# A change to a kernel

A Trainium2 kernel in Tile. Each change is traced through the code before it is run; then its result is given, and at the end why.

## The inputs

From the reference program:

~~~python
D_MODEL = 1024
BATCH = 1
SEQ = 1024
DEPTH = 1
DEC_BATCH = 1
DEC_SEQ = 32
PAST_LEN = 1024
CHUNK = 64
D_ATT = D_MODEL // 2
D_SSM = D_MODEL // 2
D_MIX = D_ATT + D_SSM
N_HEADS = D_ATT // 64
HEAD_DIM = 64
SSM_GROUP = 16
N_SSM_GROUPS = D_SSM // SSM_GROUP
STATE_DIM = 64
Q_BLOCK = 128
EPS = 1e-6
D_IN = 4 * D_ATT + 2 * D_SSM
kernel_name = 'hymba_s5_stickbreaking_stream_step'
~~~

The reference program's inputs, by name, type and shape:

~~~text
x_prompt: float32 [1, 1024, 1024]
x_sample: float32 [1, 32, 1024]
cache_k: float32 [1, 1, 1024, 8, 64]
cache_v: float32 [1, 1, 1024, 8, 64]
state_ssm_re: float32 [1, 1, 32, 64]
state_ssm_im: float32 [1, 1, 32, 64]
ln_g: float32 [1, 1024]
w_in: float32 [1, 1024, 3072]
ssm_a_re: float32 [1, 32, 64]
ssm_a_im: float32 [1, 32, 64]
ssm_log_dt: float32 [1, 32]
ssm_b_re: float32 [1, 32, 64, 16]
ssm_b_im: float32 [1, 32, 64, 16]
ssm_c_re: float32 [1, 32, 16, 64]
ssm_c_im: float32 [1, 32, 16, 64]
ssm_d: float32 [1, 512]
w_glu: float32 [1, 512, 512]
b_glu: float32 [1, 512]
g_att: float32 [1, 512]
g_ssm: float32 [1, 512]
w_out: float32 [1, 1024, 1024]
final_g: float32 [1024]
~~~

## The kernel

This version passes the check below. Parts that the changes do not touch are left out, as marked.

~~~python
import math
from contextlib import ExitStack
import concourse.bass as bass
import concourse.tile as tile
from concourse import mybir
from concourse._compat import with_exitstack
F32 = mybir.dt.float32
F32R = mybir.dt.float32r
BF = mybir.dt.bfloat16
I32 = mybir.dt.int32
AF = mybir.ActivationFunctionType
OP = mybir.AluOpType
D = 1024
TP = 1024
TS = 32
T = TP + TS
H = 8
KT = D // 128
EPS = 1e-6
TC = [(0, 256), (256, 384), (640, 416)]
NM = 416
NCH = 133
# ... lines 23 to 28 stand in the diff
PREP = [('w', 1, slice(0, 1, None)), ('x', 1), ('w', 0, slice(1, 3, None)), ('w', 1, slice(1, 3, None)), ('x', 2), ('n', 0), ('p', 3), ('x', 3), ('n', 1), ('w', 0, slice(3, 5, None)), ('p', 3), ('x', 4), ('n', 2), ('w', 1, slice(3, 5, None)), ('p', 4), ('x', 5), ('n', 3), ('w', 0, slice(5, 8, None)), ('p', 5), ('x', 6), ('n', 4), ('w', 1, slice(5, 8, None)), ('x', 7), ('n', 5), ('l', 4), ('l', 5), ('p', 60), ('n', 6), ('n', 7)]
BACK = 1000.0
PST = 34
TMB = 2
WDVE = 8
OY = 2000.0
OZ = 3000.0
PUT = 1
SL = 0.0
MAGIC = 12582912.0
TURN = 6.2831845
NEG = -1e30
CW = 1057
RATIO = (2.15, 1.2, 1.35, 0.9, 1.8, 0.7, 1.55, 0.95)
LAG = 2
GRP = 1
NWT = 4
HB = 0.0
MORE = {274: 2000, 268: -500, 119: -1000, 144: -500, 150: 1000, 206: -1500, 322: 500, 329: -1000, 17: 2000, 15: -500, 151: 1500, 131: 500, 125: -1500, 209: 1000, 118: -1000, 114: 1000, 112: 500, 190: -1500, 194: 500}
GPW = (128, 256, 384, 512, 640, 896, 1024)
ST = 2
DY = 1800.0
WY = 500.0
WSTEP = {(1, 1): 0, (2, 1): 256, (2, 5): 512}
DEC = [(2, 1, 3), (3, 0, 1)]
EARLY = (0,)
LATE = ()
ORDER = [f"{n}{m}" for n in "us" for m in range(4)] + [f"g{p}" for p in EARLY] + ["q0", "k0", "v0"] + [f"g{p}" for p in LATE]
for _p in range(1, 5):
    ORDER += ["v1"] if _p == 1 else []
    ORDER += [] if _p - 1 in EARLY + LATE else [f"g{_p - 1}"]
    ORDER += [f"v{_p}"] if 1 < _p < 4 else []
    ORDER += [f"q{_p}", f"k{_p}"] if _p < 4 else []
class Clock:
    NAMES = {"tensor": "PE", "vector": "DVE", "scalar": "ACT", "gpsimd": "POOL", "sync": "SP"}
    def __init__(self, nc):
        self.nc, self.t, self.w, self.a = nc, dict.fromkeys(self.NAMES.values(), 0.0), {}, {}
        self.free, self.bufs, self.size = {}, {}, {}
        self.dma, self.lock = 0.0, (0.0, 0.0)
        self.psum = set()
        for n, e in self.NAMES.items():
            setattr(self, n, Timed(self, getattr(nc, n), e))
    def cost(self, e, f, n, out, ins, args):
        if e == "PE":
            if f == "transpose":
                return 109.0
            if ins[1].dtype == F32:
                return max(1.77 * n, 100.0)
            return 0.4414 * n + 6
        if e == "ACT":
            return 180 + 0.83 * n
        if f == "memset":
            return 80 + 0.9 * n
        if e == "POOL":
            return 2000.0 if OP.pow in args else 180 + 1.8 * n
        if f == "tensor_tensor_scan":
            return 80 + 2.09 * n
        if f in ("tensor_scalar", "tensor_copy"):
            return 90 + 0.55 * n
        return (150 if f == "scalar_tensor_tensor" else 80) + 1.04 * n
    @staticmethod
    def span(a):
        row, at = divmod(a.offset, a.ap[0][0]) if a.ap[0][0] else (0, a.offset)
        lo = hi = at
        for st, c in a.ap[1:]:
            lo, hi = lo + min(0, st * (c - 1)), hi + max(0, st * (c - 1))
        return a.tensor.name, lo, hi + 1, row, row + a.ap[0][1]
    @staticmethod
    def last(d, n, lo, hi, r0, r1):
        return max((x[4] for x in d.get(n, ()) if x[0] < hi and lo < x[1] and x[2] < r1 and r0 < x[3]), default=0.0)
    @staticmethod
    def note(d, n, lo, hi, r0, r1, t):
        d[n] = [x for x in d.get(n, ()) if not (lo <= x[0] and x[1] <= hi and r0 <= x[2] and x[3] <= r1
                                                and x[4] <= t)] + [(lo, hi, r0, r1, t)]
    def run(self, e, f, args, kw):
        aps = [a for a in list(args) + list(kw.values()) if hasattr(a, "tensor")]
        out, ins = aps[0], aps[1:]
        size = lambda a: math.prod(c for _, c in a.ap[1:])
        o, i = self.span(out), [self.span(a) for a in ins]
        start = max([self.t[e]] + [self.last(self.w, *a) for a in i])
# ... lines 109 to 148 left out
class TimedPools:
# ... lines 150 to 153 left out
    def tile_pool(self, name, bufs=1, **kw):
# ... lines 155 to 157 left out
        self.clock, self.pool, self.name, self.bufs = clock, pool, name, bufs
# ... lines 159 to 163 left out
    def tile(self, shape, dtype, name, tag=None, bufs=None, **kw):
        t = self.pool.tile(shape, dtype, name=name, **({} if tag is None else {"tag": tag}),
                           **({} if bufs is None else {"bufs": bufs}), **kw)
        self.clock.buffer((self.name, tag or name), bufs or self.bufs, t.tensor.name if hasattr(t, "tensor") else t.name)
        return t
# ... lines 169 to 180 left out
def hymba_step(ctx, tc, xT, xn, w_in, ln_g, kcT, vc, w_glu, b_glu, w_out, g_att, g_ssm, final_g,
# ... lines 182 to 185 left out
    const = ctx.enter_context(tc.tile_pool(name="const", bufs=1))
    big = ctx.enter_context(tc.tile_pool(name="big", bufs=1))
    wst = ctx.enter_context(tc.tile_pool(name="wst", bufs=2))
    dram = ctx.enter_context(tc.tile_pool(name="dram", bufs=1, space=bass.MemoryType.DRAM))
    psum = ctx.enter_context(tc.tile_pool(name="psum", bufs=1, space=bass.MemoryType.PSUM))
    ctx.enter_context(tc.manual_schedule())
    def pt(tag, n):
        return psum.tile([128, 512], F32, name=tag, tag=tag, bufs=n)
    def p_pj():
        return pt("pj", 2)
    def p_z():
        return pt("z", 2)
    def p_tr():
        return pt("tr", 2)
    def p_pv():
        return pt("pv", 2)
    def act(out, in_, f=AF.Copy, **kw):
        nc.scalar.activation(out, in_, f, **kw)
    def tt(out, a, b, op, eng=None):
        (eng or nc.vector).tensor_tensor(out, a, b, op)
    def ts(out, a, s1, s2, o1, o2=None, eng=None):
        if o2 is None:
            (eng or nc.vector).tensor_scalar(out, a, s1, None, o1)
        else:
            (eng or nc.vector).tensor_scalar(out, a, s1, s2, o1, o2)
    lng = const.tile([128, KT], F32, name="lng")
    xh = big.tile([128, KT, T], F32R, name="xh")
    xl = big.tile([128, KT, T], F32R, name="xl")
    raw_t, hi_t, lo_t = {}, {}, {}
    NWC = 24
    def w_load(ci):
        r = wst.tile([128, KT // 2, 128], F32, name="w_raw")
        nc.scalar.dma_start(r, w_in[ci // 2][:, KT // 2 * (ci % 2):KT // 2 * (ci % 2 + 1)])
        raw_t[ci] = r
    def w_split(ci, eng=None):
        if ci % 2 == 0:
            hi_t[ci // 2] = wst.tile([128, KT, 128], F32R, name="w_hi")
            lo_t[ci // 2] = wst.tile([128, KT, 128], F32R, name="w_lo")
        c = slice(KT // 2 * (ci % 2), KT // 2 * (ci % 2 + 1))
        h, l = hi_t[ci // 2][:, c], lo_t[ci // 2][:, c]
        act(h, raw_t[ci])
        tt(l, raw_t.pop(ci), h, OP.subtract, eng or nc.gpsimd)
    U0, GS0 = 0, 4
    V, QK, GA = [[ORDER.index(f"{a}{p}") for p in range(4)] for a in ("v", "q", "g")]
    ident = const.tile([128, 128], F32, name="ident")
    identb = const.tile([128, 128], BF, name="identb")
    maskb = const.tile([128, 160], BF, name="maskb")
    ones = const.tile([128, 1], F32, name="ones")
    nc.vector.memset(ones, 1.0)
    mhalf = const.tile([128, 1], F32, name="mhalf")
    nc.vector.memset(mhalf, -0.5)
    gatt = const.tile([128, 4], F32, name="gatt")
    gssm = const.tile([128, 4], F32, name="gssm")
    bglu = const.tile([128, 4], F32, name="bglu")
    rsA = const.tile([128, 9], F32, name="rsA")
    rsS = const.tile([128, 9], F32, name="rsS")
    Q = {}
    def open_pair0():
        p0 = ctx.enter_context(tc.tile_pool(name="p0", bufs=1))
        Q["A"] = p0.tile([128, TP], F32R, name="qA")
        Q["K"] = p0.tile([128, TP], F32R, name="kA")
        qB[0] = p0.tile([128, TP], F32R, name="qB0")
        kB[0] = p0.tile([128, TP], F32R, name="kB0")
        Q["KL"] = p0.tile([128, TP], F32R, name="kLA")
        kL[0] = p0.tile([128, TP], F32R, name="kL0")
        nc.gpsimd.memset(Q["KL"][64:128].bitcast(F32), 0.0)
        nc.gpsimd.memset(kL[0][0:64].bitcast(F32), 0.0)
        vS[0] = p0.tile([128, 8, 128], F32, name="vS0")
        Q["BD"] = p0.tile([128, 4, 64], F32, name="BD")
        nc.gpsimd.memset(Q["BD"], 0.0)
        Q["KS"] = p0.tile([128, 4, TS], F32, name="KS")
        Q["p"] = p0
    qB, kB, kL, vS = {}, {}, {}, {}
    kvst = ctx.enter_context(tc.tile_pool(name="kvst", bufs=2))
    ssm_d = dram.tile([128, 4, T], F32, name="ssm_d")
    att_d = dram.tile([128, 4, T], F32, name="att_d")
    gs_d = dram.tile([128, 4, T], F32, name="gs_d")
    tga_d = dram.tile([128, 4, T], F32, name="tga_d")
    yp_d = dram.tile([T, D], F32, name="yp_d")
    vs_d = dram.tile([TS, 4, 128], F32, name="vs_d")
    def rsqrt(out, src, inv_n, t1, t2):
        g = nc.gpsimd
        ts(t1, src, inv_n, EPS, OP.mult, OP.add, g)
        tt(out, t1, mhalf[:t1.shape[0]].to_broadcast(list(t1.shape)), OP.pow, g)
        tt(t2, out, out, OP.mult, g)
# ... lines 271 to 287 stand in the diff
    sa = s2a.enter_context(tc.tile_pool(name="sa", bufs=1))
    pin = sa.tile([128, 3, 16], F32, name="pin")
    mds = [dram.tile([256, 128], F32, name=f"md{i}") for i in range(2)]
    zz = sa.tile([128, 128], F32, name="zz", tag="WT")
    nc.vector.memset(zz, 0.0)
    xTr = xT.rearrange("(k p) t -> p k t", p=128)
    rsx = const.tile([128, T], F32, name="rsx")
    xin = tc.tile_pool(name="xin", bufs=1, side="right")
    xp = xin.__enter__()
    def x_split(k, c=slice(0, T)):
        act(xh[:, k, c], xr[k][:, c], scale=lng[:, k:k + 1])
        nc.vector.scalar_tensor_tensor(xl[:, k, c], xr[k][:, c], lng[:, k:k + 1], xh[:, k, c], OP.mult, OP.subtract)
    def x_load(b):
        m, c = blk(b)
        xq[b] = xp.tile([128, D], F32, name="xq", tag=f"xr{b % KT}")
        nc.sync.dma_start(xq[b][:m], xn[c])
    def x_sq(b):
        m, _ = blk(b)
        nc.scalar.activation(xq[b][:m], xq[b][:m], AF.Square, accum_out=rst[:m, 1, b:b + 1])
    xq = {}
    rsc = const.tile([128, 9], F32, name="rsc")
    rst = const.tile([128, 2, 9], F32, name="rst")
    def x_rs():
        for b in range(9):
            if b == 1:
                x_load(8)
            yield at(xq[b], lead=300.0)
            x_sq(b)
        rsqrt(rsc, rst[:, 1], 1.0 / D, rst[:, 0], rst[:, 1])
        yield at(rsc)
        for i, (t0, n) in enumerate(TC):
            pb = p_tr()
            for b in range(t0 // 128, (t0 + n + 127) // 128):
                m, c = blk(b)
                nc.tensor.matmul(pb[:, c.start - t0:c.stop - t0], rsc[:m, b:b + 1].to_broadcast([m, 128]),
                                 ident[:m, :m], start=True, stop=True)
            act(rsx[:, t0:t0 + n], pb[:, :n])
            done.add(f"rs{i}")
            yield 3 if i == 0 else 1
    def blk(b):
        return min(128, T - 128 * b), slice(128 * b, min(T, 128 * b + 128))
    w01 = [ss.tile([128, KT, 128], F32, name="w01", tag="U", bufs=2) for _ in range(2)]
    def w01_load(c, k, eng=None):
        (eng or nc.sync).dma_start(w01[c][:, k], w_in[c][:, k])
    def w01_split(c, k):
        act(hi_t[c][:, k], w01[c][:, k])
        tt(lo_t[c][:, k], w01[c][:, k], hi_t[c][:, k], OP.subtract)
    P = sa.tile([128, 24, 16], F32, name="P")
    PW = sa.tile([128, 2, 16, 9], F32, name="PW")
    n_p = [0]
    def pv():
        n_p[0] += 1
        return P[:, n_p[0] - 1]
    def stt(out, a, sc, b_, o1, o2):
        nc.vector.scalar_tensor_tensor(out, a, sc, b_, o1, o2)
    def exp_(out, x, t1, t2):
        ts(t1, x, 1.4426950408889634, MAGIC, OP.mult, OP.add)
        yield
        ts(t1, t1, MAGIC, -126.0, OP.subtract, OP.max)
        yield
        ts(t1, t1, 127.0, None, OP.min)
        yield
        stt(t2, t1, -0.693359375, x, OP.mult, OP.add)
        yield
        stt(t2, t1, 2.12194440e-4, t2, OP.mult, OP.add)
        yield
        ts(out, t2, 1.0 / 5040, None, OP.mult)
        yield
        for i in range(6, 0, -1):
            stt(out, out, 1.0 / math.factorial(i), t2, OP.add, OP.mult)
            yield
        ts(t1, t1, 127.0, 8388608.0, OP.add, OP.mult)
        yield
        ki = sa.tile([128, 16], I32, name="ki")
        nc.vector.tensor_copy(ki, t1)
        yield
        stt(out, out, 1.0, ki.bitcast(F32), OP.add, OP.mult)
        yield
    m8, ph, pl, p8 = pv(), pv(), pv(), pv()
    are, aim, ldt = pin[:, 0], pin[:, 1], pin[:, 2]
    dt, mag, ang, fr, fi, w1, w2, w3, phi, den, x1, x2, sn, cs_, ar1 = [pv() for _ in range(15)]
# ... lines 369 to 405 left out
    def some(n):
        for _ in range(n):
            next(pa, None)
    xr = [xp.tile([128, T], F32, name=f"xr{k}") for k in range(KT)]
# ... lines 410 to 413 left out
    act(rsx[:, 0:1], ones)
    warm = p_tr()
    for _ in range(WARM):
        nc.tensor.matmul(warm[:, :128], zz, zz, start=True, stop=True)
    nc.sync.dma_start(lng, ln_g)
    first = slice(0, TC[0][1]), slice(TC[0][1], T)
    nc.sync.dma_start(xr[0][:, first[0]], xTr[:, 0, first[0]])
    w01_load(0, slice(0, 1))
# ... lines 422 to 435 left out
    nc.sync.dma_start(gssm, g_ssm)
# ... lines 437 to 443 left out
    nc.vector.memset(rst[:, 1], 1.0)
    w01_split(0, slice(0, 1))
# ... lines 446 to 460 left out
    tasks, done = [], set()
    now = [0]
    def spawn(g):
        tasks.append([0, g])
    def tick():
        now[0] += 1
        for t in list(tasks):
            while True:
                w = t[0]
                if (w not in done) if isinstance(w, str) else (w() > nc.now()) if callable(w) else (w > now[0]):
# ... lines 471 to 477 left out
    def at(*aps, lead=0.0):
        return lambda: nc.ready(*aps) - lead
# ... lines 480 to 495 left out
    def proj(ci, evac, bank=p_pj, step=None):
        wh, wl = hi_t.pop(ci), lo_t.pop(ci)
        for i, (t0, n) in enumerate(TC):
# ... lines 499 to 513 left out
    def proj_first(evacs, banks):
        ps = [[b() for _ in TC] for b in banks]
        wait = 0
        for c, k in [(0, k) for k in range(LEAD)] + [(c, k - LEAD * c) for k in range(LEAD, KT) for c in range(2)] + \
# ... lines 518 to 522 left out
            for n_, (i, f) in enumerate(mms):
                t0, n = TC[i]
# ... lines 525 to 530 left out
                if c and k == KT - 2 and f < 2:
                    w_split(4 + f, nc.vector)
                    done.add(f'w{f}')
                    if f:
                        w_load(6)
            if k == KT - 1:
                for i, (t0, n) in enumerate(TC):
# ... lines 538 to 540 left out
    def put(dst, src):
        later.append([PUT, lambda: nc.sync.dma_start(dst, src)])
    def scaled(i, t0, n, ps, st):
        o = st.tile([128, NM], F32, name="kv_out")
# ... lines 545 to 549 left out
    def split_q(p, st):
        def evac(i, t0, n, ps):
            m = min(n, TP - t0)
            c = slice(t0, t0 + m)
# ... lines 554 to 559 left out
            if m < n:
                for hh in range(2):
                    r = slice(64 * hh, 64 * hh + 64)
                    act(Q["BD"][r, p, 32 * hh:32 * hh + 32], qo[r, m:n])
        return evac
    def split_k(p, st):
        def evac(i, t0, n, ps):
            m = min(n, TP - t0)
            c = slice(t0, t0 + m)
            ko = scaled(i, t0, n, ps, st)
            put(kT_out[p * 128:(p + 1) * 128, t0:t0 + n], ko[:, :n])
# ... lines 571 to 580 left out
    def split_v(p, st):
        def evac(i, t0, n, ps):
            vo = scaled(i, t0, n, ps, st)
            put(vT_out[p * 128:(p + 1) * 128, t0:t0 + n], vo[:, :n])
            def fin():
                m = min(n, TP - t0)
                nb = m // 128
                pp = p_tr()
                for b in range(nb):
                    nc.tensor.transpose(pp[:, b * 128:(b + 1) * 128], vo[:, b * 128:(b + 1) * 128], ident)
                if m < n:
                    nc.tensor.transpose(pp[0:TS, nb * 128:(nb + 1) * 128], vo[:, m:n], ident)
                b0 = t0 // 128
                act(vS[p % 2][:, b0:b0 + nb], pp[:, :nb * 128].rearrange("p (b c) -> p b c", b=nb))
                if m < n:
                    e = pp[0:TS, nb * 128:(nb + 1) * 128]
                    vn = st.tile([128, NM], F32, name="kv_out")
                    act(vn[0:TS, 0:128], e)
                    put(vs_d[:, p], vn[0:TS, 0:128])
            later.append([5, fin])
        return evac
    def silu(i, t0, n, ps, st, dst):
        zo = scaled(i, t0, n, ps, st)
        sg = st.tile([128, NM], F32, name="kv_out")
        act(sg[:, :n], zo[:, :n], AF.Sigmoid)
        tt(sg[:, :n], sg[:, :n], zo[:, :n], OP.mult)
        put(dst[:, t0:t0 + n], sg[:, :n])
# ... lines 608 to 611 left out
    def drain(g):
        for _ in g:
            pass
    with ExitStack() as s1:
        Y1 = {}
        def open_y1():
# ... lines 618 to 620 left out
            y1 = s1.enter_context(tc.tile_pool(name="y1", bufs=1, side="right"))
            Y1["y"] = y1.tile([128, 4, T], F32, name="y_nat")
            Y1["p"] = y1
            done.add("open")
        gp = nc.gpsimd
# ... lines 626 to 639 left out
        def cm(*a):
            for _ in cms(*a):
# ... lines 642 to 676 left out
        def params_d():
# ... lines 678 to 691 left out
            for _ in cms(bb[:, 0], bb[:, 1], bm[:, 0], bm[:, 1], frb, fib, tb):
                yield dve()
            done.add("pd")
        M = {m: {} for m in range(4)}
        RT = sa.tile([128, 2, 16, NK], F32, name="RT")
        def angles():
# ... lines 698 to 718 left out
            done.add("pb")
            yield 2
            params_c()
            done.add("pc")
# ... lines 723 to 728 left out
        def s_tables(m):
            z = M[m]
            g = slice(4 * m, 4 * m + 4)
            yield from after("T", m - 1)
# ... lines 733 to 752 left out
            for _ in cmw(W.rearrange("p r q j c -> p (r q) j c"), two(Pm, 0, slice(0, 8)),
                         two(Pm, 2, slice(0, 8)), three(Bm), t):
                pass
            z.update(cb=cb, W=W, Pm=Pm, cv=cv)
            yield at(cb, cv)
            ts(cb[:, 1], cb[:, 1], -1.0, None, OP.mult, None, gp)
            ts(cv[:, 1], cv[:, 1], -1.0, None, OP.mult, None, gp)
            gp.tensor_copy(cv[:, 2], cv[:, 0])
            done.add(f"W{m}")
        def s_tables2(m):
            z = M[m]
            g = slice(4 * m, 4 * m + 4)
# ... lines 765 to 777 left out
            gp.memset(dec[:, :, 0:1], 0.0)
            gp.memset(dec[:, :, 129:130], 0.0)
# ... lines 780 to 788 left out
            done.add(f"rot{m}")
# ... lines 790 to 793 left out
            for _ in cmw(V.rearrange("p r q j c -> p (r q) j c"), two(Pm, 0, slice(1, 9)),
                         two(Pm, 3, slice(1, 9)), three(cv), t):
                pass
            done.add(f"V{m}")
        def s_mats(m):
# ... lines 799 to 801 left out
            yield at(W, cb)
            yield from after("B", m - 1)
            WT = sa.tile([128, 2, 4, 128], F32, name="WT")
            for r in range(2):
                pp = p_tr()
                for a in range(4):
                    nc.tensor.transpose(pp[:, a * 128:(a + 1) * 128],
                                        W[:, r, a].rearrange("p j c -> p (j c)"), ident)
                act(WT[:, r], pp.rearrange("p (a b) -> p a b", a=4))
# ... lines 811 to 822 left out
            rr = slice(96, 128)
# ... lines 824 to 827 left out
            yield at(Ms, lead=300.0)
            nc.sync.dma_start(md[0:128], Ms.rearrange("p c g -> p (c g)"))
            z["WT"] = WT
            done.add(f"T{m}")
            yield from after("Y", m - TMB)
            yield "open"
            Tm = Y1["p"].tile([128, 8, 128], F32, name="Tm", bufs=TMB)
            yield at(md[0:128], lead=500.0)
# ... lines 836 to 838 left out
            done.add(f"M{m}")
        def u_store(m, uj):
            yield at(uj, lead=300.0)
            UD[m] = dram.tile([8, 128, NCH], F32, name="ud", bufs=4)
            nc.sync.dma_start(UD[m].rearrange("j p n -> p j n"), uj)
            done.add(f"u{m}")
        def u_raw(m):
            uj = ss.tile([128, 8, NCH], F32, name="uj", bufs=2)
            def scale(i, t0, n):
                yield f"rs{i}"
# ... lines 849 to 852 left out
            def evac(i, t0, n, ps):
# ... lines 854 to 857 left out
                spawn(scale(i, t0, n))
            return evac
        def parts(t0, n):
            mm = min(n, TP - t0)
            return [(slice(c, c + (e - a) // 8), slice(a, e), slice(t0 + a, t0 + e))
# ... lines 863 to 865 left out
        def u_evac(m):
            uj = None
            def evac(i, t0, n, ps):
# ... lines 869 to 874 left out
                if i == 2:
                    spawn(u_store(m, uj))
            return evac
        UD = {}
        def u_load(m):
            yield f"u{m}"
            yield from after("Y", m - 2)
            yield at(UD[m], lead=500.0)
# ... lines 883 to 885 left out
            done.add(f"U{m}")
        def s_states(m):
            z = M[m]
            yield f"U{m}"
            yield f"T{m}"
            yield from after("Y", m - 2)
            U, WT = z["U"], z["WT"]
            yield at(U, WT)
            yield "open"
            b = Y1["p"].tile([128, 2, 4, NB], F32, name="bst", bufs=2)
# ... lines 896 to 904 left out
            done.add(f"B{m}")
# ... lines 906 to 908 left out
            n1 = slice(1, NB)
            gp.memset(E[:, :, :, 0:1], 0.0)
# ... lines 911 to 913 left out
            for _ in cmr(E[..., n1], rot[..., n1], b[..., n1], t[..., n1], True):
# ... lines 915 to 922 left out
            for _ in cmr(b, rot, E, t):
                yield dve()
            z["S"] = b
            done.add(f"S{m}")
            yield at(b, lead=500.0)
# ... lines 928 to 930 left out
        def s_out(m):
            z = M[m]
            yield f"S{m}"
            yield f"V{m}"
            yield f"M{m}"
            U, Tm, V, S = z["U"], z["Tm"], z["V"], z["S"]
            yield at(U, Tm, S, V, lead=SL)
            Tg = Tm.rearrange("p i (c g) -> p (i c) g", g=8)
            Y = ss.tile([128, 8, NCH], F32, name="Y")
            Yv = Y.rearrange("p (a h) n -> p h a n", h=2)
            for a0 in (0, 2):
                py = [p_z(), p_z()]
                for a in (a0, a0 + 1):
                    o = [py[g2][:, (a - a0) * NCH:(a - a0 + 1) * NCH] for g2 in range(2)]
                    for g2 in range(2):
                        nc.tensor.matmul(o[g2], Tg[:, :, 2 * a + g2], U[:, 2 * a + g2], start=True, stop=False)
                    for g2 in range(2):
                        r = slice(64 * g2, 64 * g2 + 64)
                        for ri in range(2):
                            nc.tensor.matmul(o[g2], V[r, ri, a].rearrange("p i c -> p (i c)"),
                                             S[r, ri, a, 0:NCH], start=False, stop=(ri == 1))
                for g2 in range(2):
                    act(Yv[:, g2, a0:a0 + 2], py[g2][:, :2 * NCH].rearrange("p (g n) -> p g n", g=2),
                        AF.Gelu_apprx_tanh)
                yield 1
            yd = dram.tile([128, 8, NCH], F32, name="yd", bufs=2)
            yield at(Y, lead=300.0)
            nc.sync.dma_start(yd, Y)
            yield at(yd, lead=500.0)
            yj = ss.tile([128, 8, NCH], F32, name="yj", tag="uj", bufs=2)
            nc.sync.dma_start(yj, yd.rearrange("(i c) g n -> (c g) i n", c=16))
            done.add(f"Y{m}")
            yield at(yj, lead=200.0)
            act(Y1["y"][:, m, 0:TP].rearrange("p (n i) -> p i n", i=8), yj[:, ::-1, 0:128])
            act(Y1["y"][:, m, TP:T].rearrange("p (n i) -> p i n", i=8), yj[:, ::-1, 129:133])
            done.add(f"y{m}")
        def gs_evac(m):
            def evac(i, t0, n, ps):
                put(gs_d[:, m, t0:t0 + n], scaled(i, t0, n, ps, kvst)[:, :n])
            return evac
        ev = {}
        def at_step(slot, k, f, *a):
            ev.setdefault((slot, k), []).append((f, a))
        def slot(i, g):
            for k, _ in enumerate(g):
                tick()
                for f, a in ev.pop((i + k // 24, k % 24), []):
                    f(*a)
            assert not [e for e in ev if e[0] == i], ev
        at_step(RSS // 24, RSS % 24, spawn, x_rs())
        at_step(PST // 24, PST % 24, spawn, angles())
        at_step(PST // 24, PST % 24, spawn, params_d())
        done.add("pa")
        at_step(2, 14, open_y1)
        at_step(0, 23, spawn, s_tables(0))
        for m in range(4):
            at_step(1, 0, spawn, u_load(m))
            at_step(1, 0, spawn, s_mats(m))
            if m < 3:
                at_step(1, 0, spawn, s_tables(m + 1))
            at_step(1, 0, spawn, s_out(m))
            at_step(1, 1, spawn, s_states(m))
            at_step(1, 1, spawn, s_tables2(m))
        def glu_weights():
            for f in ("V3", "T3", "B3"):
                yield f
            s2a.close()
            gw = s1.enter_context(tc.tile_pool(name="gw", bufs=1, side="right"))
            G["h"] = gw.tile([128, 4, 512], F32R, name="wgh")
            G["l"] = gw.tile([128, 4, 512], F32R, name="wgl")
            for k in range(4):
                r = gw.tile([128, 512], F32, name="wgr", bufs=2)
                nc.sync.dma_start(r, w_glu[:, k])
                yield at(r, lead=200.0)
                yield dve()
                act(G["h"][:, k], r)
                tt(G["l"][:, k], r, G["h"][:, k], OP.subtract)
            done.add("GW")
        def open_glu():
            yield "y3"
            yield "GW"
            nc.sync.dma_start(st_out, fin)
            s2.close()
# ... lines 1014 to 1020 stand in the diff
            def g(i, *a):
                yield f"rs{i}"
                yield f"u{m - 2}"
                f(i, *a)
            return lambda *a: spawn(g(*a))
        G = {}
        YH = {}
        def glu_y(i):
            t0, n = TC[i]
            gl = G["p"]
            yh = gl.tile([128, 4, NM], F32R, name="yh")
            yl = gl.tile([128, 4, NM], F32R, name="yl")
            act(yh[:, :, :n], Y1["y"][:, :, t0:t0 + n])
            tt(yl[:, :, :n], Y1["y"][:, :, t0:t0 + n], yh[:, :, :n], OP.subtract)
# ... lines 1035 to 1043 stand in the diff
                for k in range(4):
                    for f, (a, b) in enumerate(((G["h"], yh), (G["h"], yl), (G["l"], yh))):
                        nc.tensor.matmul(ps[:, :n], a[:, k, m * 128:(m + 1) * 128], b[:, k, :n],
                                         start=(k == 0 and f == 0), stop=(k == 3 and f == 2))
                sg = G["p"].tile([128, NM], F32, name="sg", bufs=2)
# ... lines 1049 to 1055 stand in the diff
                    act(sg[:, :n], yv, AF.Square)
# ... lines 1057 to 1088 stand in the diff
                nc.t["PE"] += 400.0
                tick()
        b0 = iter((p_z, p_z, p_pv, p_pj, p_pj, p_pv))
        slot(0, proj_first([u_raw(0), u_raw(1)], [lambda: next(b0)()] * 2))
        b2 = iter((p_z, p_z, p_pv))
        slot(2, proj(U0 + 2, lag(2), lambda: next(b2)()))
        slot(3, proj(U0 + 3, lag(3), p_c))
        for m in range(4):
            slot(4 + m, proj(GS0 + m, gs_evac(m), p_c))
        for n, p in enumerate(EARLY):
            slot(8 + n, proj(GA[p], ga_evac(p, kvst), p_c))
        until("G")
        n = 8 + len(EARLY)
        slot(n, proj(QK[0], split_q(0, kvst)))
        slot(n + 1, proj(QK[0] + 1, split_k(0, kvst)))
        slot(n + 2, proj(V[0], split_v(0, kvst)))
        for i, p in enumerate(LATE):
            slot(n + 3 + i, proj(GA[p], ga_evac(p, kvst)))
        while tasks:
            nc.t["PE"] += 400.0
            tick()
        flush()
    p1 = ctx.enter_context(tc.tile_pool(name="p1", bufs=1))
    Q["sqA"] = p1.tile([128, T], F32, name="sqA")
    s3 = ctx.enter_context(ExitStack())
    at = s3.enter_context(tc.tile_pool(name="at", bufs=1))
    qB[1] = at.tile([128, TP], F32R, name="qB1")
    kB[1] = at.tile([128, TP], F32R, name="kB1")
    kL[1] = at.tile([128, TP], F32R, name="kL1")
    nc.gpsimd.memset(kL[1][0:64].bitcast(F32), 0.0)
    vS[1] = at.tile([128, 8, 128], F32, name="vS1")
    NC_ = 2
    cbuf = [at.tile([128, CW], F32, name=f"cb{i}") for i in range(NC_)]
    own = at.tile([128, TP], BF, name="own")
    nc.gpsimd.memset(own[:, 0:TP - 128], 0.0)
    nc.vector.tensor_copy(own[:, TP - 128:TP], ident)
    n_c = [0]
    attT = {}
    flags = set()
    ratio = [1.0]
    attS = at.tile([128, 4, TS], F32, name="attS")
    SC = 1.0 / 8.0
    def z_tile(mms, width, dst):
        ps = p_z()
        for i, (a, b, nn) in enumerate(mms):
            nc.tensor.matmul(ps[:, :nn], a, b, start=(i == 0), stop=(i == len(mms) - 1))
        act(dst[0], ps[:, :width], AF.Sigmoid, scale=-SC)
        act(dst[1], ps[:, :width], AF.Sigmoid, scale=SC)
    def beta(n):
        if n <= 512:
            return at.tile([128, 512], F32, name="betaS", bufs=2)
        return at.tile([128, CW - 1], F32, name="betaL", bufs=4)
    def c_tile():
        n_c[0] += 1
        return cbuf[n_c[0] % NC_]
    def s1_unit(p, h, j, out):
        q = Q["A"] if h == 0 else qB[p % 2]
        k = Q["K"] if h == 0 else kB[p % 2]
        kl = Q["KL"] if h == 0 else kL[p % 2]
        nm = 256 * (j + 1)
        fin = None
        for t in (2 * j, 2 * j + 1):
            n = 128 * (t + 1)
            c, be = c_tile(), beta(n if t % 2 else n + 128)
            out.append(be)
            o = CW - 1 - n
            qs = slice(128 * t, 128 * t + 128)
            for s0 in range(0, nm, 512):
                e = min(s0 + 512, max(n, s0 + 256))
                w = min(e, n) - s0
                mms = [(q[:, qs], k[:, s0:e], e - s0), (q[:, qs], kl[:, s0:e], e - s0)]
                z_tile(mms, w, (c[:, o + s0:o + s0 + w], be[:, s0:s0 + w]))
                if fin is not None:
                    s1_fin(*fin)
                    fin = None
                yield 2 * (e - s0 + 6) / 2.4 + 55
            fin = c, be, n
        s1_fin(*fin)
    def s1_fin(c, be, n):
        o = CW - 1 - n
# ... lines 1169 to 1185 left out
    def pop_pv():
        _, c, f = pvq.pop(0)
# ... lines 1188 to 1196 left out
    def w_tile():
        n_w[0] += 1
        while any(i <= n_w[0] - NWT for i, _, _ in pvq):
            pop_pv()
        return at.tile([128, 512], F32, name="wt", bufs=NWT)
    def wt_copy(pp, c0, n, nk=128):
# ... lines 1203 to 1205 left out
        act(w[:nk, c0:n], pp[:nk, c0:n])
        return w
    def s3_unit(p, h, j, ba, bb_):
# ... lines 1209 to 1211 left out
        if h == 1:
# ... lines 1213 to 1215 left out
            tg = at.tile([128, 256], F32, name="tg", bufs=2)
            nc.sync.dma_start(tg, tga_d[:, p, 256 * j:256 * j + 256])
        def pv_mm(blocks, w):
            def f():
                if st["n"] == 0:
                    st["ps"] = p_pv()
                for kb, c0 in blocks:
                    r = slice(64 * (kb % 2), 64 * (kb % 2) + 64)
# ... lines 1224 to 1229 left out
        def end():
            if h == 0:
                attT[p, j] = at.tile([128, 256], F32, name="attT", bufs=4)
            a = attT[p, j]
            main = slice(64 * h, 64 * h + 64)
            oth = slice(64 - 64 * h, 128 - 64 * h)
# ... lines 1236 to 1238 left out
            if h == 1:
                c = slice(256 * j, 256 * j + 256)
                add_sq(p, c, a)
                nc.vector.scalar_tensor_tensor(a, a, gatt[:, p:p + 1], tg, OP.mult, OP.mult)
# ... lines 1243 to 1246 left out
        for kp in range(j + 1):
# ... lines 1248 to 1256 left out
            pp = p_tr()
            for b, kb, c0 in lay:
                nc.tensor.transpose(pp[:, c0:c0 + 128], b[:, 128 * kb:128 * kb + 128], ident)
            w = wt_copy(pp, 128 if last else 0, 512)
            yield 121 * len(lay)
            yield push_pv([n_w[0]], 4 * 262 / 2.4, pv_mm(blocks, w))
    def chain(*gs):
        for g in gs:
# ... lines 1265 to 1267 left out
    def k_load(qd, i):
        p = 2 * qd + i % 2
        kraw[i] = at.tile([128, 512], F32, name="kc_raw", bufs=4)
        nc.sync.dma_start(kraw[i], kcT[p * 128:(p + 1) * 128, 512 * (i // 2):512 * (i // 2) + 512])
    def v_load(qd, i):
        kraw[i] = at.tile([128, 2, 256], F32, name="kc_raw", bufs=4)
        if i == 4:
            nc.sync.dma_start(kraw[i][0:TS, 0], vs_d[:, 2 * qd:2 * qd + 2].rearrange("k p c -> k (p c)"))
# ... lines 1276 to 1278 left out
    def decode_s1(qd, out):
        c, be = c_tile(), beta(CW - 1)
        out.append(be)
        for g in range(2):
# ... lines 1283 to 1287 left out
            sg = slice(512 * g, 512 * g + 512)
            act(c[:, sg], ps, AF.Sigmoid, scale=-SC)
            act(be[:, sg], ps, AF.Sigmoid, scale=SC)
# ... lines 1291 to 1293 left out
        for i in range(2):
            r = slice(64 * i, 64 * i + 64)
            nc.tensor.matmul(ps[r, :TS], Q["BD"][:, 2 * qd + i], Q["KS"][:, 2 * qd + i], start=True, stop=False)
            nc.tensor.matmul(ps[r, :TS], identb[:, r], maskb[:, 128:160], start=False, stop=True)
        act(c[:, 1024:1056], ps[:, :TS], AF.Sigmoid, scale=-SC)
        act(be[:, 1024:1056], ps[:, :TS], AF.Sigmoid, scale=SC)
        yield 600.0
        s1_fin(c, be, CW - 1)
    def decode_s3(qd, be):
        st = {"n": 0}
        def mm(blocks, w, v, nk, last=False):
            def f():
# ... lines 1306 to 1312 left out
                if last:
                    R = at.tile([128, 64], F32, name="dec_o")
                    for i in range(4):
                        r = slice(32 * i, 32 * i + 32)
# ... lines 1317 to 1319 left out
        def end():
            pp = p_tr()
            nc.tensor.transpose(pp[0:64, 0:128], st["R"][:, 0:64], ident)
            pr = pp[0:64, 0:128].rearrange("p (a h q) -> p h a q", h=2, q=32)
            for h in range(2):
                act(attS[64 * h:64 * h + 64, 2 * qd:2 * qd + 2], pr[:, h])
            for p in (2 * qd, 2 * qd + 1):
                a = attS[:, p]
                add_sq(p, slice(TP, T), a)
                nc.vector.scalar_tensor_tensor(a, a, gatt[:, p:p + 1], tgs[:, p % 2], OP.mult, OP.mult)
                nc.sync.dma_start(att_d[:, p, TP:T], a)
            flags.add(f"dec{qd}")
        tgs = at.tile([128, 2, TS], F32, name="tgs")
        for g in range(3):
            if g == 2:
# ... lines 1335 to 1337 left out
                nc.sync.dma_start(tgs, tga_d[:, 2 * qd:2 * qd + 2, TP:T])
            nb = 4 if g < 2 else 1
            nk = 128 if g < 2 else TS
            pp = p_tr()
            for b in range(nb):
                k0 = 512 * g + 128 * b
                nc.tensor.transpose(pp[0:nk, b * 128:b * 128 + 128], be[:, k0:k0 + nk], ident)
            w = wt_copy(pp, 0, 128 * nb, nk=nk)
            idw = n_w[0]
            yield 121.0 * nb
            if g == 2:
                yield push_pv([idw], 500.0, mm([0], w, kraw.pop(4), TS, True))
# ... lines 1350 to 1362 left out
        live = []
# ... lines 1364 to 1413 left out
    def add_sq(p, c, a):
# ... lines 1415 to 1417 left out
        else:
            t = at.tile([128, 256], F32, name="sqt", bufs=2)
# ... lines 1420 to 1468 left out
    def wout_split(k):
        full = wr.pop(k, None)
        for c in range(2):
            cs = slice(512 * c, 512 * c + 512)
            r = full[:, cs] if full is not None else wr.pop((k, c))
            act(xh[:, k, cs], r)
            tt(xl[:, k, cs], r, xh[:, k, cs], OP.subtract, nc.gpsimd if c else None)
            yield WY
    HALF = (slice(0, 512), slice(512, 1024))
    LAST = (slice(0, 512), slice(512, 768), slice(768, 1024))
# ... lines 1479 to 1486 left out
    def o_load(d, b, B=B, i=None):
        n, tsl = blk(b)
        i = b if i is None else i
        nc.sync.dma_start(B["O"][:, i % 2, :, :n], d[:, :, tsl])
    def x_load_(d, b, B=B, i=None):
        n, tsl = blk(b)
        i = b if i is None else i
        nc.sync.dma_start(B["x"][i % 4][:n], d[tsl])
    def out_split(b, B=B, i=None):
        n, _ = blk(b)
# ... lines 1497 to 1501 left out
    def out_half(br, rs, b, bank, B=B, i=None):
        n, _ = blk(b)
        i = b if i is None else i
        S, x = B["S"][i % 2], B["x"][i % 4]
        for cs in HALF if n == 128 else LAST:
            m = cs.stop - cs.start
            ps = bank()
            for k in range(4):
                w = [a[:, 4 * br + k, cs] for a in (xh, xl)]
# ... lines 1511 to 1516 left out
                for f, (a, b_) in enumerate(mms):
                    nc.tensor.matmul(ps[:a.shape[1], :m], a, b_, start=(k == 0 and f == 0),
                                     stop=(k == 3 and f == len(mms) - 1))
                yield len(mms) * (m + 6) / 2.4
            o, r = x[:n, cs], rs[:n, b:b + 1]
# ... lines 1522 to 1526 left out
    def piece(t, c0):
        n = t.shape[2]
        cs = slice(c0, c0 + n)
        for k, e in ((0, None), (2, nc.gpsimd)):
            act(xh[:, 4 + k:6 + k, cs], t[:, k:k + 2])
            tt(xl[:, 4 + k:6 + k, cs], t[:, k:k + 2], xh[:, 4 + k:6 + k, cs], OP.subtract, e)
# ... lines 1533 to 1545 left out
    def out_early():
        if "S1_2" in flags and "O" not in B:
            open_out()
            for i in range(2):
                o_load(ssm_d, order[i], B, i)
# ... lines 1551 to 1559 left out
    def ssm_half():
        for i, b in enumerate(order):
            if i < 8:
                out_split(order[i + 1], B, i + 1)
            if i + 2 < 9:
                o_load(ssm_d, order[i + 2], B, i + 2)
                if i:
                    x_load_(xn, order[i + 2], B, i + 2)
            for k, c in enumerate(out_half(1, rsS, b, p_pj, B, i)):
# ... lines 1569 to 1585 left out
    def ssm_store(i):
        n, tsl = blk(order[i])
        nc.sync.dma_start(yp_d[tsl], B["x"][i % 4][:n])
    def gate(p, **kw):
        return [] if p in EARLY + LATE else [proj(GA[p], ga_evac(p, kvst), **kw)]
# ... lines 1591 to 1594 left out
    fills = [proj(V[1], split_v(1, kvst))] + gate(0) + qk(1) + gate(1) + \
        [need("att0"), proj(V[2], split_v(2, kvst))] + qk(2) + gate(2) + \
# ... lines 1597 to 1600 left out
    else:
        fills += qk(3) + [wout_pre()] + gate(3, **last)
# ... lines 1603 to 1607 left out
    with ExitStack() as s4:
        ou = s4.enter_context(tc.tile_pool(name="ou", bufs=1))
# ... lines 1610 to 1617 left out
        def norm_sum(i):
            b = order[i]
            n, tsl = blk(b)
            pp = p_tr()
            nc.tensor.matmul(pp[:n, 0:1], Q["sqA"][:, tsl], ones, start=True, stop=True)
            nc.vector.tensor_copy(rsc[:n, b:b + 1], pp[:n, 0:1])
            rsqrt(rsA[:n, b:b + 1], rsc[:n, b:b + 1], 1.0 / 512, rst[:n, 0, b:b + 1], rst[:n, 1, b:b + 1])
        R = {}
        def norm(i, c):
            n, _ = blk(order[i])
# ... lines 1628 to 1631 left out
            cs = pieces[c]
            q = r[:, 2 * (c > 0):2 * (c > 0) + 1]
            sq = ou.tile([128, 512], F32, name="sqy", bufs=2)
            nc.scalar.activation(sq[:n, :cs.stop - cs.start], C["x"][i % 4][:n, cs], AF.Square, accum_out=q)
# ... lines 1636 to 1648 left out
        def scale(i, cs=slice(0, D)):
            n, _ = blk(order[i])
            y = C["x"][i % 4][:n, cs]
            nc.vector.scalar_tensor_tensor(y, y, R[i][:n, 1:2], gf[:n, cs], OP.mult, OP.mult)
        def store(i, cs=slice(0, D)):
            n, tsl = blk(order[i])
            nc.sync.dma_start(y_out[tsl, cs], C["x"][i % 4][:n, cs])
# ... lines 1656 to 1674 left out
        for n, _ in enumerate(fill):
# ... lines 1676 to 1681 left out
        for i, b in enumerate(order):
# ... lines 1683 to 1686 left out
            for k, _ in enumerate(out_half(0, rsA, b, bank, C, i)):
# ... lines 1688 to 1703 left out
        for cs in HALF:
            scale(8, cs)
            store(8, cs)
def _layout(i):
# ... lines 1708 to 1711 left out
    perm = np.concatenate([m * 128 + np.arange(128).reshape(8, 16).T.reshape(-1) for m in range(4)])
    w = A["w_in"][0]
    q, k, v, ga, u, gs = [w[:, 512 * j:512 * j + 512] for j in range(6)]
    u, gs = u[:, perm], gs[:, perm]
    c = lambda a, m: a[:, 128 * m:128 * m + 128]
    order = [c({"u": u, "s": gs, "q": q, "k": k, "v": v, "g": ga}[n[0]], int(n[1])) for n in ORDER]
# ... lines 1718 to 1721 left out
    col = lambda a: a.reshape(-1, 128).T
# ... lines 1723 to 1734 left out
    dsk[112:128] = A["ssm_d"][0].reshape(32, 16).T
# ... lines 1736 to 1741 left out
    return {
        "xT": x.T, "xn": x, "w_in": w_in, "ln_g": col(A["ln_g"][0]),
        "kcT": A["cache_k"][0, 0].reshape(1024, 512).T, "vc": A["cache_v"][0, 0].reshape(1024, 512),
# ... lines 1745 to 1749 left out
_OUTS = [("y_out", (T, D)), ("kT_out", (512, T)), ("vT_out", (512, T)), ("st_out", (128, 4, 16))]
def kernel(**inputs):
# ... lines 1752 to 1765 left out
    y, kT, vT, st = (np.asarray(r[n]) for n, _ in _OUTS)
    heads = lambda a, n: a.T.reshape(1, 1, n, 8, 64)
    state = lambda a: a.reshape(2, 64, 16).transpose(2, 0, 1).reshape(1, 1, 32, 64)
    out = (y[:TP][None], y[TP:][None], heads(kT[:, :TP], TP), heads(vT[:, :TP], TP),
           state(st[:, 0]), state(st[:, 1]), heads(kT[:, TP:], TS), heads(vT[:, TP:], TS),
           state(st[:, 2]), state(st[:, 3]))
    return tuple(np.ascontiguousarray(a) for a in out)
~~~

## The check

Each version is built for the chip and then run in the instruction-level simulator with its race detector on. The run must end, and the outputs must be finite and agree with the reference within bounds. A version can fail by a data race, a semaphore race, a deadlock, NaN or inf, wrong values, a read of memory that it has not written, or a refusal by the build. The simulator fills memory that was never written with NaN and refuses most reads of bytes that still belong to an earlier tile. Tile gives a tile its slot at its first write; tiles of one tag take their slots in the order in which the code first writes them, while other ready work may be reordered; a deadlock over slots is found when the kernel is built. The race detector takes semaphore waits and drains, with what follows from them, as order. Queue order serves between TensorE's matmuls and transposes, except in the row-tile case below; on another engine it does not order a compute instruction's write after an earlier compute instruction's read, whatever the distance. It also counts as data races, when nothing orders them, two engines on one PSUM bank and 32-partition quadrant, reads included; two matmuls from different row tiles of one tiling mode into one bank and quadrant; and two Pool instructions in which different Q7 cores both read or both write the same 16 partitions, the cores being counted from each operand's start partition. A wait on an engine's compute instruction covers its earlier compute instructions. Most reads of SBUF or PSUM bytes last written under another tensor's name are refused, padding included.

## Change 1, to the kernel above

~~~diff
--- before.py
+++ after.py
@@ -23,6 +23,7 @@
 NB = 134
 NK = 25
 RSS = 28
+GPG = (1, 1, 0)
 LEAD = 1
 WARM = 9
 WL = {1: ((1, slice(0, 1)),), 2: ((0, slice(1, 3)), (1, slice(1, 3))), 4: ((0, slice(3, 8)),), 5: ((1, slice(3, 8)),)}
@@ -271,17 +272,21 @@
         tt(t2, t2, t1, OP.mult, g)
         ts(t2, t2, -0.5, 1.5, OP.mult, OP.add, g)
         tt(out, out, t2, OP.mult, g)
-    def sums(rs, sq):
+    def sums(i, rs, sq):
         pp = p_tr()
-        s_, a_, b_ = rsc, rst[:, 0], rst[:, 1]
-        nc.vector.memset(s_, 1.0)
-        for b in range(9):
-            n = min(128, T - 128 * b)
-            nc.tensor.matmul(pp[:n, b:b + 1], sq[:, 128 * b:128 * b + n], ones,
-                             start=True, stop=True)
-        nc.vector.tensor_copy(s_[:, 0:8], pp[:, 0:8])
-        nc.vector.tensor_copy(s_[0:TS, 8:9], pp[0:TS, 8:9])
-        rsqrt(rs, s_, 1.0 / 512, a_, b_)
+        t0, n = TC[i]
+        bs = range(t0 // 128, (t0 + n + 127) // 128)
+        c = slice(bs[0], bs[-1] + 1)
+        s_, a_, b_ = rsc[:, c], rst[:, 0, c], rst[:, 1, c]
+        if i == 2:
+            nc.vector.memset(s_, 1.0)
+        for b in bs:
+            m, e = blk(b)
+            nc.tensor.matmul(pp[:m, b:b + 1], sq[:, e.start - t0:e.stop - t0], ones, start=True, stop=True)
+        nc.vector.tensor_copy(rsc[:, bs[0]:min(8, bs[-1] + 1)], pp[:, bs[0]:min(8, bs[-1] + 1)])
+        if i == 2:
+            nc.vector.tensor_copy(rsc[0:TS, 8:9], pp[0:TS, 8:9])
+        rsqrt(rs[:, c], s_, 1.0 / 512, a_, b_)
     s2 = ExitStack()
     ss = s2.enter_context(tc.tile_pool(name="ss", bufs=1))
     s2a = s2.enter_context(ExitStack())
@@ -1014,7 +1019,6 @@
             open_pair0()
             gl = s1.enter_context(tc.tile_pool(name="gl", bufs=1, side="right"))
             G["p"] = gl
-            Y1["sq"] = gl.tile([128, T], F32, name="sqS")
             done.add("G")
         def lag(m):
             f = u_evac(m)
@@ -1035,9 +1039,12 @@
             YH[i] = yh, yl
         def glu(i):
             yield "G" if i == 0 else f"glu{i - 1}"
+            if i == 2:
+                yield "gate0"
             glu_y(i)
             t0, n = TC[i]
             yh, yl = YH[i]
+            Y1["sq", i] = G["p"].tile([128, NM], F32, name="sqS", bufs=2)
             yield at(yh[:, :, :n], yl[:, :, :n], G["h"], G["l"])
             for m in range(4):
                 ps = p_z()
@@ -1049,7 +1056,7 @@
                 act(sg[:, :n], ps[:, :n], AF.Sigmoid, bias=bglu[:, m:m + 1])
                 yv = Y1["y"][:, m, t0:t0 + n]
                 tt(yv, yv, sg[:, :n], OP.mult)
-                sq = Y1["sq"][:, t0:t0 + n]
+                sq = Y1["sq", i][:, :n]
                 if m == 0:
                     act(sq, yv, AF.Square)
                 else:
@@ -1057,32 +1064,35 @@
                     tt(sq, sq, sg[:, :n], OP.add, nc.gpsimd)
                 yield 2
             done.add(f"glu{i}")
-        tg = {}
-        def gate_load(m):
-            tg[m] = G["p"].tile([128, T], F32, name="gs", tag=("yl", "yh")[m % 2])
-            nc.sync.dma_start(tg[m], gs_d[:, m])
-        def ssm_gate():
-            yield "glu2"
-            gate_load(0)
-            gate_load(1)
-            for m in range(4):
-                yield at(tg[m], lead=500.0)
-                yv = Y1["y"][:, m]
-                nc.vector.scalar_tensor_tensor(yv, yv, gssm[:, m:m + 1], tg[m], OP.mult, OP.mult)
-                sg = Y1["p"].tile([128, T], F32, name="sgs", tag="bst", bufs=2)
-                act(sg, tg[m], AF.Sigmoid)
-                tt(yv, yv, sg, OP.mult, gp)
-                put(ssm_d[:, m], yv)
-                if m < 2:
-                    gate_load(m + 2)
+        def gate(i):
+            yield f"glu{i}"
+            if i:
+                yield f"gate{i - 1}"
+            t0, n = TC[i]
+            cs = slice(t0, t0 + n)
+            g = [G["p"].tile([128, 2, NM], F32, name="gs", bufs=2) for _ in range(2)]
+            for h in range(2):
+                nc.sync.dma_start(g[h][:, :, :n], gs_d[:, 2 * h:2 * h + 2, cs])
+            for h in range(2):
+                gh = g[h][:, :, :n]
+                yield at(gh, lead=300.0)
+                sg = Y1["p"].tile([128, 2, NM], F32, name="sgs", tag="bst", bufs=2)
+                act(sg[:, :, :n], gh, AF.Sigmoid)
+                for m in (2 * h, 2 * h + 1):
+                    yv = Y1["y"][:, m, cs]
+                    nc.vector.scalar_tensor_tensor(yv, yv, gssm[:, m:m + 1], gh[:, m % 2], OP.mult, OP.mult)
+                yv = Y1["y"][:, 2 * h:2 * h + 2, cs]
+                tt(yv, yv, sg[:, :, :n], OP.mult, GPG[i] and gp)
+                put(ssm_d[:, 2 * h:2 * h + 2, cs], yv)
                 yield dve(yv)
-            yield at(Y1["sq"])
-            sums(rsS, Y1["sq"])
+            sums(i, rsS, Y1["sq", i])
+            done.add(f"gate{i}")
         at_step(2, 20, spawn, glu_weights())
         at_step(6, 0, spawn, open_glu())
         for i in range(3):
             at_step(6, 0, spawn, glu(i))
-        at_step(6, 0, spawn, ssm_gate())
+        for i in range(3):
+            at_step(6, 0, spawn, gate(i))
         def until(f):
             while f not in done:
                 assert tasks
~~~

### Trace

1. Hunks in order.
   - A constant `GPG = (1, 1, 0)` is added.
   - `sums` becomes per token chunk. It touches columns `c` of `rsc`, `rst`, `rs` and one `tr` bank.
   - `sqS` leaves `open_glu` and becomes `[128, NM]`, bufs=2, allocated in `glu(i)`. `glu(2)` also waits for `gate0`.
   - `gate_load`/`ssm_gate` become `gate(i)` for three chunks. It uses a new tag `gs` with 2 buffers, `sgs` in tag `bst`, and chunked reads of `gs_d` and writes of `ssm_d`.
   - Three `gate` tasks are spawned at (6, 0).

2. Indices in `sums`.
   - i=0: `TC[0]=(0,256)` gives `bs`=0..1 and c=0:2. The `sq` slices are 0:128 and 128:256.
   - i=1: (256,384) gives `bs`=2..4 and c=2:5. The slices are 0:128, 128:256, 256:384.
   - i=2: (640,416) gives `bs`=5..8 and c=5:9. Block 8 has m=32 and slice 384:416, inside NM=416.
   - The PSUM copy takes `bs[0]:min(8, bs[-1]+1)`: 0:2, 2:5, 5:8. Every column copied was written on 128 partitions by this call's matmuls.
   - Column 8 is read on `0:TS` only, exactly the 32 rows written. All nine columns of `rsS` are covered once.

3. Is `rsc[32:128, 8]` a valid number? At i=2 `memset(s_, 1.0)` covers columns 5:9 before the copies, so rows 32 and up of column 8 hold 1.0 and `rsqrt` stays finite. At i=0 and 1 every row of the columns is written by the copy. The copies are on VectorE, which can read PSUM; `rsqrt` on GpSimd touches SBUF only. The shape of `t1` is `[128, 2]`, `[128, 3]`, `[128, 4]`, and `mhalf[:128].to_broadcast(list(t1.shape))` matches each.

4. Is an earlier value of `rsc`/`rst` still needed? `x_rs` reads `rsc` for `rsx`, and `u_raw`'s scale and `lag` wait on `rs{i}`. The y3 chain needs u3, and `lag` waits on `rs{i}` for all three i, so all `rsx` matmuls are issued before G. The tile tracker orders the overwrite after those reads.

5. Names. `blk` is a local of the outer function, defined after `sums` but before any call. `gate` is bound again later by `def gate(p, **kw)` in the same function scope. The calls `gate(i)` in `at_step(6, 0, spawn, gate(i))` are evaluated before that rebinding, and the generator body does not look up `gate`. The later `gate(0)` in `fills` gets the new one. `GPG[2] and gp` is 0, and `(eng or nc.vector)` turns it into VectorE.

6. Waits between tasks.
   - glu0 waits for G.
   - gate0 waits for glu0; glu1 waits for glu0.
   - glu2 waits for glu1 and gate0.
   - gate1 waits for glu1 and gate0.
   - gate2 waits for glu2 and gate1.
   
   No cycle exists. The removed wait is `yield "glu2"` before all gating; each chunk now needs only its own glu, since `yv` is restricted to `cs` and glu(i+1) touches other columns.

7. Slots of `sqS`, bufs=2. glu0 takes slot 0, glu1 takes slot 1, and glu2 takes slot 0 again. The last reader of tile 0 is the matmul of `sums(0)`, issued before `done.add("gate0")`, and glu(2) stops at `yield "gate0"` before allocating. This closes the slot deadlock. No new `sqS` follows glu2, so sq1 and sq2 stay live together in two slots.

8. Slots of `gs`. gate(i) takes two tiles. All their readers are issued before `done.add(f"gate{i}")`, and gate(i+1) yields on that before it loads. `sgs` alternates in `bst` and is read by the `tt` right after, with no yield in between. Its size is 2*416*4 = 3328 B against 2*4*134*4 = 4288 B for `bst`.

9. Does the first `sgs` take a `bst` slot that a state task still needs? The last `b` is `z["S"]`, read by `s_out(3)` before y3. The tail of `s_states(3)` waits with lead 500, while `s_out(3)` waits for S itself with `lead=SL` = 0. So the tail falls due no later than the output work. `open_glu`'s store of `fin` comes earlier too.

10. Is `gs_d` written before gate(0) reads it? The old loads came after glu2; now they come after glu0. Head pair h=1 needs `gs_d[:, 2:4, 0:256]`, whose `put` for m=3 falls early in slot 7 (chunk i=0 is first). G needs y3: u3 leaves the PE in slot 3, then follow a DRAM store and load, states, output, another DRAM round trip and the GLU weights. A slot is about 24*1056*0.44 ns + issue, roughly 11 to 12 us. `open_glu` is spawned only at slot 6. The printed order places slot 8 (`EARLY`) and `until("G")` before the projections that need G, so the arrangement expects G around slot 8. No line forces gs3 before gate0, so the order rests on timing. For a failure G and the four `glu(0)` rounds would have to fit between slot 6 step 0 and the beginning of slot 7. After G these cost at least 8 ticks plus the weight and `yh` waits. Possible, unlikely.

11. Stores. `put(ssm_d[:, 2h:2h+2, cs], yv)` captures `src` as a parameter, so rebinding `yv` does no harm. `yv` is not written again, and `flush()` precedes the close of `s1`. The six regions cover all of `ssm_d`: 2 pairs times 256+384+416 = 1056 columns.

12. Arithmetic. Both versions compute y*gssm*gs*sigmoid(gs). `gh[:, m % 2]` picks m=0,1 from g[0] and m=2,3 from g[1]. The sigmoid reads `gh` without altering it. Sums of squares are taken in glu before gating, as before.

13. Engines. The Pool `tt` has SBUF operands only, all starting at partition 0, so Q7 cores keep to their own partitions. The `sums` bank is obtained, written and read with no yield between, and dependencies order PE and DVE on it.

14. Space in bytes at the GLU.
    - const: 5792.
    - big: 67584.
    - wst: 20480.
    - kvst: 3328.
    - p0: 30208 by the printed lines.
    - y1: 16896 + 8192 + 8576 = 33664.
    - gw: 16384 + 4096 = 20480.
    - gl new: 13312 (yh, yl) + 6656 (gs) + 3328 (sqS) + 3328 (sg) = 26624; old: 20864.
    
    The sum is 208160 against 212992 (208 KiB usable by the Trainium skill's "SBUF — State Buffer"). This leaves 4832 B. Tiles in left-out lines, such as where `E`, `t` and `rot` live, decide the rest. `E` is used after B3 while `s2a` may be closed, so it is in `ss` or `y1`. In `ss` nothing is added here, since `s2.close()` precedes `gl`; one such tile in `y1` adds 4288 and still fits. Printed lines show no overflow.

15. Weighing. Indices, slots, waits and operand rules all close. Two residual risks remain: the 5760 B of growth against a thin margin, and the earlier read of `gs_d`. The riskiest new access is `nc.sync.dma_start(g[h]..., gs_d...)` in gate(0), held back by `yield f"glu{i}"` behind G and y3. The riskiest reuse is `sqS` at glu2, closed by `yield "gate0"`. The forecast is a pass, with a build refusal for space as the next likeliest result.

Verdict before the run: it passes the check (chance of passing: 77 in 100).

### Result

The version passed the check.

## Why change 1 passed

A near version deadlocked:

~~~text
DeadlockException: Deadlock detected!
Tile sqS_2218 (needed by I-2297, InstActivation from kernel.py::179) is waiting for a slot of tag 'sqS' (without tag= or offset=, a tile's tag is its name) of pool 'gl' (bufs=2); all of that tag's slots are held by sqS_1886, sqS_2042.
Tile z_2363 (needed by I-2364, InstMatmult from kernel.py::179) is waiting for a slot of tag 'z' (without tag= or offset=, a tile's tag is its name) of pool 'psum' (bufs=2); all of that tag's slots are held by z_2311, z_2339.
If the tiles on a line above must be live at the same time, raise bufs= for their tag or give some of them another tag.
  line 1768, in kernel: with tile.TileContext(nc) as tc:
~~~

From that version to this one:

~~~diff
--- before.py
+++ after.py
@@ -1040,4 +1040,6 @@
         def glu(i):
             yield "G" if i == 0 else f"glu{i - 1}"
+            if i == 2:
+                yield "gate0"
             glu_y(i)
             t0, n = TC[i]
@@ -1065,4 +1067,6 @@
         def gate(i):
             yield f"glu{i}"
+            if i:
+                yield f"gate{i - 1}"
             t0, n = TC[i]
             cs = slice(t0, t0 + n)
@@ -1083,4 +1087,5 @@
                 yield dve(yv)
             sums(i, rsS, Y1["sq", i])
+            done.add(f"gate{i}")
         at_step(2, 20, spawn, glu_weights())
         at_step(6, 0, spawn, open_glu())
~~~

The easiest place to break is the third chunk's sum tile. `Y1["sq", i]` comes from tag `sqS` with `bufs=2`, so the tile of `glu(2)` needs the slot of the tile of `glu(0)`. That tile's last reader is the matmul in `sums(0, rsS, Y1["sq", 0])`, at the end of `gate(0)`.

In this version `glu(2)` stops at `yield "gate0"`, and `done.add(f"gate{i}")` stands after `sums(...)`. Every reader of the first tile is therefore issued before the third tile's first write, the `act(sq, yv, AF.Square)` at m=0.

The near version lacked both lines. Its message shows `sqS_2218` wanted by an InstActivation while `sqS_1886` and `sqS_2042` hold the two slots: a third tile with neither earlier one released. The waiting `z_2363` is likely the knock-on. ScalarE evacuates `z` banks in order behind the blocked Square, so TensorE stalls before it reaches the `sums(0)` matmuls; the message does not name those instructions.

The rule is that a slot returns only after all accessors of its tile, while each engine here keeps the written order. The first half comes from Tile's slot allocation and the message; the second is inferred from `tc.manual_schedule()`, and the message does not state it.

On a chip. No chip run of this version is shown, and a pass in the simulator leaves that open.

The trace in hindsight. The forecast was right. Step 7 decided it: it found three tiles in two slots, named the matmul of `sums(0)` as the last reader, and closed the case with `yield "gate0"`. Recounted, the space sum over the printed tiles gives 208160 B, and the chunk columns 0:2, 2:5 and 5:9 cover all nine. Steps 10 and 14 left doubts: the `gs_d` read ordered only by timing, and tiles in left-out lines. The pass settles both for the simulator and the build. Step 9 rested partly on the unprinted tail of `s_states`.

To carry over. When one long-lived tile is split into more per-chunk tiles than its tag has slots, find the last reader of the oldest tile and check that a wait places it before the first write of the tile that reuses its slot.
